# A change to a kernel

A Trainium2 kernel in raw Bass. Each change is traced through the code before it is run; then its result is given, and at the end why.

## The inputs

From the reference program:

~~~python
D_MODEL = 1024
BATCH = 1
SEQ = 512
DEPTH = 1
DEC_BATCH = 1
DEC_SEQ = 64
PAST_LEN = 512
CHUNK = 64
EPS = 1e-6
MIX_W = D_MODEL
SSD_W = MIX_W // 2
S5_W = MIX_W - SSD_W
SSD_HEAD_DIM = 64
SSD_HEADS = SSD_W // SSD_HEAD_DIM
SSD_GROUPS = 2
SSD_STATE = 128
CONV_K = 4
CONV_CH = SSD_W + 2 * SSD_GROUPS * SSD_STATE
S5_GROUP_CH = 16
S5_GROUPS = S5_W // S5_GROUP_CH
S5_STATE = 64
N_PROJ = SSD_W + CONV_CH + SSD_HEADS + S5_W
MEM_LEN = 256
X_HEADS = 4
X_HEAD_DIM = D_MODEL // X_HEADS
N_EXPERT_GROUPS = 4
EXPERTS_PER_GROUP = 8
N_EXPERTS = N_EXPERT_GROUPS * EXPERTS_PER_GROUP
TOP_K_INNER = 2
EXPERT_FF = 256
kernel_name = "hymba_ssd_s5_memxattn_hmoe_stream_step"
~~~

The reference program's inputs, by name, type and shape:

~~~text
x_prompt: float32 [1, 512, 1024]
x_sample: float32 [1, 64, 1024]
cache_conv: float32 [1, 1, 3, 1024]
state_ssd: float32 [1, 1, 8, 64, 128]
state_s5_re: float32 [1, 1, 32, 64]
state_s5_im: float32 [1, 1, 32, 64]
cache_mem_k: float32 [1, 1, 256, 4, 256]
cache_mem_v: float32 [1, 1, 256, 4, 256]
mem_prompt: float32 [1, 256, 1024]
norm_mix: float32 [1, 1024]
w_in: float32 [1, 1024, 2056]
conv_w: float32 [1, 4, 1024]
conv_b: float32 [1, 1024]
dt_bias: float32 [1, 8]
a_log: float32 [1, 8]
d_skip: float32 [1, 8]
ssd_norm: float32 [1, 512]
s5_a_re: float32 [1, 32, 64]
s5_a_im: float32 [1, 32, 64]
s5_log_dt: float32 [1, 32]
s5_b_re: float32 [1, 32, 64, 16]
s5_b_im: float32 [1, 32, 64, 16]
s5_c_re: float32 [1, 32, 16, 64]
s5_c_im: float32 [1, 32, 16, 64]
s5_d: float32 [1, 32, 16]
s5_w_glu: float32 [1, 512, 512]
w_out: float32 [1, 1024, 1024]
norm_x: float32 [1, 1024]
norm_mem: float32 [1, 1024]
w_q: float32 [1, 1024, 1024]
w_k: float32 [1, 1024, 1024]
w_v: float32 [1, 1024, 1024]
w_o: float32 [1, 1024, 1024]
norm_ffn: float32 [1, 1024]
w_router_group: float32 [1, 1024, 4]
b_router_group: float32 [1, 4]
w_router_expert: float32 [1, 1024, 4, 8]
b_router_expert: float32 [1, 4, 8]
w_gate: float32 [1, 32, 1024, 256]
w_up: float32 [1, 32, 1024, 256]
w_down: float32 [1, 32, 256, 1024]
norm_final: float32 [1024]
~~~

## The kernel

This version passes the check below. Parts that the changes do not touch are left out, as marked.

~~~python
from contextlib import ExitStack
import concourse.bass as bass
from concourse import mybir
ALU = mybir.AluOpType
ACT = mybir.ActivationFunctionType
AX = mybir.AxisListType
F32 = mybir.dt.float32
I32 = mybir.dt.int32
U32 = mybir.dt.uint32
P = 128
D = 1024
KD = D // P
NP, NS = 512, 64
T = NP + NS
TOK = [(0, 128), (128, 128), (256, 128), (384, 128), (512, 64)]
NT = len(TOK)
HALF = T // 2
EPS = 1e-6
SSD_W, S5_W = 512, 512
HEADS, HD, NST = 8, 64, 128
CONV_K, CONV_CH = 4, 1024
N_PROJ = 2056
COL_Z, COL_XBC, COL_DT, COL_U = 0, 512, 1536, 1544
GRP, GC, SN = 32, 16, 64
Q8 = 8
NJ = T // Q8
PAIRS = GRP // 2
SUP = NJ // 8
MEM, XH, XD = 256, 4, 256
NG, EG, NE, FF = 4, 8, 32, 256
CW = 256
SLOTS = 6
CONV_COLS = 3 + NP + 3 + NS
# ... lines 34 to 40 stand in the diff
PASSES = -(-T // CAP)
SETS = 5
BODY = 4
SKIP = float(1 << 12)
FAR = -1e30
O_STEP = NT + 2
Q_FILL = {0: [(4, 0), (5, 0)], 1: [(6, 0)], 2: [(7, 0)], 3: [(4, 1)], 4: [(5, 1)], 5: [(6, 1)], 6: [(7, 1)]}
LATE = [4, 0, 1, 2, 3]
BY_PE = [2, 3]
Q_FIRST = [(m, h) for m in range(4) for h in range(2)][1:]
TWO_PI = 6.283185307179586
PI_A, PI_B, PI_C = 6.28125, 0.0019350051879882812, 3.0199159819e-07
MAGIC = 12582912.0
AS_GIVEN = ["x_prompt", "x_sample", "cache_mem_v", "norm_x", "norm_ffn", "norm_final", "w_gate", "w_up", "w_down"]
RETURNED = [("y_prompt", (1, NP, D)), ("y_sample", (1, NS, D)), ("conv", (P, 48)), ("ssd", (2, P, HEADS * HD)),
            ("s5", (P, 64)), ("mem_k", (P, KD * MEM)), ("mem_v", (MEM, D))]
def plan_psum():
    plan = []
    def add(stage, who, *index):
        plan.append((stage, index, who))
    add("u", "dve", 0, 0)
    add("u", "dve", 1, 0)
    add("xss", "act", 0)
    add("u", "dve", 2, 0)
    add("xss", "act", 1)
    add("u", "dve", 3, 0)
    for m in range(4):
        add("u", "dve", m, 1)
    for m in range(4):
        for h in range(2):
            add("z", "act", m, h)
    for b in range(8):
        add("wT", "dve" if b % 2 else "act", b)
    for b in range(8):
        add("v", "dve", b)
    add("dtf", "act")
    add("tap", "act")
    add("dt", "dve")
    for m in range(8):
        for h in range(2):
            add("xbc", "act", m, h)
    for i in range(5):
        if i < 4:
            for g2 in range(2):
                add("y", "act", i, g2)
        if i >= 1:
            for h in range(2):
                add("yT", "dve", i - 1, h)
    for m in range(4):
        for h in range(2):
            add("glu", "act", m, h)
    add("mss", "act")
    def prep(c):
        add("tot", "act", c)
        add("cs", "act", c)
        for hg in range(2):
            add("seg", "act", c, hg)
        add("cb", "dve", c)
        add("xs", "dve", c)
        add("bt", "act", c)
    prep(0)
    for c in range(NT):
        if c + 1 < NT:
            prep(c + 1)
        if c > 0:
            add("yoff", "dve", c)
        add("ydiag", "dve", c)
        add("state", "dve", c)
        if c < 4:
            add("v_mem", "act", c, 0)
            add("v_mem", "act", c, 1)
    for c in range(2):
        add("k_mem", "act", c, 0)
        add("k_mem", "act", c, 1)
    add("ssq", "dve")
    add("k_mem", "act", 2, 0)
    add("k_mem", "act", 2, 1)
    add("rbc", "dve", 0)
    add("rbc", "dve", 1)
    add("k_mem", "act", 3, 0)
# ... lines 121 to 167 left out
def build(nc, a, o):
# ... lines 169 to 178 left out
    with ExitStack() as ctx:
# ... lines 180 to 309 left out
        before = passing.take(NT, NE)
# ... lines 311 to 395 left out
        gx_copied, gy_copied = sem("gather_index_copied"), sem("scatter_index_copied")
# ... lines 397 to 401 left out
        yo_act, yo_dve = sem("rows_by_act"), sem("rows_by_dve")
# ... lines 403 to 477 left out
        def _(sp):
# ... lines 479 to 573 left out
            def rows_scattered(p):
                first = p * (LAST + 1)
                for b in range(2):
                    sp.wait_ge(scattered[b], 16 * (first + LAST + 1) - 16 * b)
                    sp.sem_inc(rows_seen, 1)
# ... lines 579 to 605 left out
        def _(pool):
# ... lines 607 to 654 left out
                if c >= 2:
                    wait_filled(pool, "state", c - 2)
                pool.tensor_tensor(XDE[b][0:L], XDT[b][0:L],
                                   expo[0:L, b, 0:HEADS].unsqueeze(2).to_broadcast([L, HEADS, HD]), ALU.mult)\
                    .then_inc(xde_ready, 1)
            pool.wait_ge(da_ready, 1)
            wait_filled(pool, "xbc", 7, 1)
            spread_decays(1)
            wait_filled(pool, "y", 3, 1)
            spread_decays(0)
            pool.wait_ge(conv_done, 8)
            skip_product(0)
            skip_product(1)
            for c in range(NT):
                decayed_inputs(c)
                if c + 2 < NT:
                    spread_decays(c + 2)
                    skip_product(c + 2)
            for turn_ in range(DEAL):
                step(pool.iota(iot[:, turn_:CAP:DEAL], [[1, CAP // DEAL]], base=turn_ * (CAP // DEAL),
                               channel_multiplier=0))
            step(pool.iota(iot[:, CAP:CAP + NT], [[P, NT]], base=0, channel_multiplier=1))
            step(pool.iota(iot[:, CAP + NT:CAP + 2 * NT], [[2 * P, NT]], base=0, channel_multiplier=2))
            pool.iota(iot[:, CAP + 2 * NT:], [[-1, NE]], base=NE, channel_multiplier=0).then_inc(iota_ready, 1)
            wait_filled(pool, "pv", 2 * NT - 1)
            for b in range(2):
                pool.memset(xg[b][0:XS], 0.0).then_inc(xg_zero, 1)
            pool.wait_ge(xg_zero, 2)
            pool.wait_ge(f_stored[2], 16)
            pool.memset(last_rows, 0.0).then_inc(last_zeroed, 1)
            for i in range(3):
                pool.wait_ge(f_stored[i], 16 * len(range(i, NT, 3)))
            def gather(n, i, p, reused=True):
                b, N = n % 2, NE * p + 2 * i + n
                if reused:
                    pool.wait_ge(turned_x, N - 1)
                    pool.wait_ge(xT_dve, N - 1)
                    pool.sem_inc(waits_done, 1)
                    pool.tensor_copy(cur_x[0:CAP, b:b + 1], idx_x[0:CAP, bass.ds(2 * i + n, 1)]).then_inc(gx_copied, 1)
                    pool.wait_ge(gx_copied, (NE - 2) * p + 2 * i + (n - 1))
                    pool.sem_inc(waits_done, 1)
                    rows_now = cur_x[0:CAP, b:b + 1]
                else:
                    rows_now = idx_x[0:CAP, n:n + 1]
                pool.indirect_dma_start(
                    out=xg[b][0:CAP], out_offset=None, in_=xf_dram[:, :],
                    in_offset=bass.IndirectOffsetOnAxis(ap=rows_now, axis=0),
                    bounds_check=T - 1, oob_is_err=False).then_inc(gathered[b], 16)
            def scatter(n, i, p, reused=True):
                b, N = n % 2, NE * p + 2 * i + n
                if reused:
                    pool.wait_ge(scattered[b], 16 * (NE // 2) * p + 16 * i + 16 * (n // 2) - fewer(b, p))
                    pool.sem_inc(waits_done, 1)
                pool.tensor_copy(cur_y[0:CAP, b:b + 1], idx_y[0:CAP, bass.ds(2 * i + n, 1)]).then_inc(gy_copied, 1)
                pool.wait_ge(gy_copied, N + 1)
                pool.wait_ge(yo_act, N + 2)
                pool.wait_ge(yo_dve, N + 2)
                pool.sem_inc(waits_done, 1)
                pool.indirect_dma_start(
                    out=y2_dram[:, :], out_offset=bass.IndirectOffsetOnAxis(ap=cur_y[0:CAP, b:b + 1], axis=0),
                    in_=yo[b][0:CAP], in_offset=None,
                    bounds_check=2 * T - 1, oob_is_err=False).then_inc(scattered[b], 16)
            def pool_pass(p):
                again = not isinstance(p, int)
                pool.wait_ge(idx_ready, p + 1)
                pool.sem_inc(waits_done, 1)
                for n in range(3):
                    gather(n, 0, p, reused=n >= 2)
                if not again:
                    pool.wait_ge(last_zeroed, 1)
                    pool.indirect_dma_start(
                        out=y2_dram[:, :], out_offset=bass.IndirectOffsetOnAxis(ap=idx_y[0:CAP, NE - 1:NE], axis=0),
                        in_=last_rows, in_offset=None,
                        bounds_check=2 * T - 1, oob_is_err=False).then_inc(zeros_scattered, 16)
                for n in range(3):
                    gather(n + 3, 0, p)
                    scatter(n, 0, p, reused=again or n >= 2)
                with pool.Fori(0, (NE - 6) // 2) as i:
                    for n in range(3, 5):
                        gather(n + 3, i, p)
                        scatter(n, i, p)
                for n in range(NE - 3, NE if again else NE - 1):
                    scatter(n, 0, p)
                for b in range(2):
                    pool.wait_ge(scattered[b], 16 * (NE // 2) * p + 16 * (NE // 2) - 16 * b)
                pool.sem_inc(pass_done, 1)
            pool_pass(0)
            overflow_passes(pool, pool_pass)
        @block.tensor
        def _(pe):
            def claim(*key):
                j = job[key]
                if j >= 8:
                    who, m = rank[j - 8]
                    pe.wait_ge(emptied[who], m)
                return banks[j % 8]
            def turn(out, in_):
                m = in_.shape[0]
                return pe.transpose(out, in_, ident[0:m, 0:m])
            def turn_rows(stage, t, first, L):
                for h in range(2):
                    ps = claim(stage, t, h)
                    if h == 0:
                        pe.wait_ge(normed, first + t + 1)
                    for k in range(4):
                        kk = 4 * h + k
                        m = turn(ps[:, P * k:P * k + L], rows[0:L, t % 3, P * kk:P * (kk + 1)])
                    m.then_inc(filled, 1)
            pe.wait_ge(ident_ready, 1)
            def project_half(stage, c, mt, h, x, await_k=None):
                ps = claim(stage, mt, h)
                for k in range(KD):
                    if await_k is not None:
                        await_k(k)
                    m = pe.matmul(ps[:, 0:HALF], slot(c)[:, k, P * (mt % 2):P * (mt % 2 + 1)],
                                  x[:, k, HALF * h:HALF * (h + 1)], start=(k == 0), stop=(k == KD - 1))
                m.then_inc(filled, 1)
            def project(stage, first_chunk, m0, m1, x):
                for mt in range(m0, m1):
                    c = first_chunk + mt // 2
                    wait_chunk(pe, c)
                    for h in range(2):
                        project_half(stage, c, mt, h, x)
            def x_squares_total(h):
                ps = claim("xss", h)
                pe.wait_ge(x_summed, h + 1)
                pe.matmul(ps[:, 0:HALF], ones[:, :], squares[h][:, 0, :], start=True, stop=True).then_inc(filled, 1)
            def gained_ready(h, k):
                if k == 0:
                    pe.wait_ge(gained_dve, 4 * (h + 1))
                if k == 4:
                    pe.wait_ge(gained_act, 4 * (h + 1))
            def project_u(mt, h):
                if (mt, h) == (0, 0):
                    pe.wait_ge(u_first_loaded, 16)
                else:
                    wait_chunk(pe, CH_U + mt // 2)
                ps = claim("u", mt, h)
                for k in range(KD):
                    if mt == 0:
                        gained_ready(h, k)
                    m = pe.matmul(ps[:, 0:HALF], slot(CH_U + mt // 2)[:, k, P * (mt % 2):P * (mt % 2 + 1)],
                                  gained[h][:, k, :], start=(k == 0), stop=(k == KD - 1))
                m.then_inc(filled, 1)
            project_u(0, 0)
            project_u(1, 0)
            pe.wait_ge(ones_ready, 1)
            x_squares_total(0)
            project_u(2, 0)
            x_squares_total(1)
            project_u(3, 0)
            for mt in range(4):
                project_u(mt, 1)
            pe.wait_ge(consts, 1)
            def x_normed_ready(h):
                return lambda k: pe.wait_ge(x_normed, 8 * h + k + 1)
            wait_chunk(pe, CH_Z)
            for h in range(2):
                project_half("z", CH_Z, 0, h, xT, x_normed_ready(h))
            project("z", CH_Z, 1, 4, xT)
            for b in range(8):
                ps = claim("wT", b)
                if b == 0:
                    pe.wait_ge(R_ready, 1)
                for i in range(4):
                    q, ri = 2 * b + i // 2, i % 2
# ... lines 821 to 1175 left out
            pe.matmul(ps[:, 0:NE], ones[:, :], before[:, NT - 1, :], start=True, stop=False)
            for k in range(2):
                m = pe.matmul(ps[:, 0:NE], ones[0:NS, :], ind[0:NS, NT - 1, k, :], start=False, stop=(k == 1))
            m.then_inc(filled, 1)
            for who in ("act", "dve"):
                pe.wait_ge(emptied[who], count[who])
            def turn_x(pp, b):
                pe.wait_ge(gathered[b], 16 * pp + 16)
                for k in range(4):
                    m = turn(banks[b][:, CAP * k:CAP * (k + 1)], xg[b][0:CAP, 4 + k::KD])
                m.then_inc(turned_x, 1)
            def turn_first(pp, p):
                turn_x(pp, 0)
                for k in range(4):
                    m = turn(banks[1][:, CAP * k:CAP * (k + 1)], xg[0][0:CAP, k::KD])
                m.then_inc(first_turned, 1)
            def gate_up(N, n, i, p, reused=True):
                s, b = set_of(n), n % 2
                gate, up = [w.rearrange("p (k n) -> p k n", k=KD) for w in WSET[s][0:2]]
                pe.wait_ge(xT_act, N + 1)
                pe.wait_ge(xT_dve, N + 1)
                if reused:
                    pe.wait_ge(hid_ready, N)
                for part, (w, done) in enumerate(((gate, gate_done), (up, gu_done))):
                    wait_expert_chunk(pe, part, n, i, p)
                    for j in range(2):
                        for k in range(KD):
                            for half in range(2):
                                cols = slice(HD * half, HD * (half + 1))
                                m = pe.matmul(banks[2 + part][cols, CAP * j:CAP * (j + 1)], w[:, k, j::2][:, cols],
                                              xgT[b][:, k, 0:CAP], start=(k == 0), stop=(k == KD - 1))
                    m.then_inc(done, 1)
            def down_rows(N, n, i, p, reused=True):
                s, b = set_of(n), n % 2
                down = WSET[s][2]
                pe.wait_ge(hid_ready, N + 1)
                wait_expert_chunk(pe, 2, n, i, p)
                if reused:
                    pe.wait_ge(yo_act, N)
                    pe.wait_ge(yo_dve, N)
                for r in range(3):
                    for j in range(2):
                        for blk, quarter in [(0, r), (1, r), (2, r), (r, 3)]:
                            m = pe.matmul(down_block(b, blk, quarter), hid[b][:, j, DB * blk:min(CAP, DB * (blk + 1))],
                                          down[:, D * j + CW * quarter:D * j + CW * (quarter + 1)],
                                          start=(j == 0), stop=(j == 1))
                    if r > 0:
                        m.then_inc(dn_done, 1)
            def pe_pass(p):
                again = not isinstance(p, int)
                N0 = NE * p
                if again:
                    pe.wait_ge(oh_ready, p + NT)
                    for t in range(NT):
                        m = slot_table(banks[0], t)
                    m.then_inc(slots_filled, 1)
                pe.wait_ge(idx_ready, p + 1)
                turn_first(N0 // 2 if not again else p * (NE // 2), p)
                gate_up(N0, 0, 0, p, reused=again)
                turn_x(p * (NE // 2), 1)
                if not again:
                    pe.wait_ge(last_chosen, 1)
                    for t, (t0, L) in enumerate(TOK):
                        m = turn(banks[6 + t // 4][0:CAP, t0 % 512:t0 % 512 + L], last_oh[0:L, t, :])
                    m.then_inc(last_turned, 1)
                down_rows(N0, 0, 0, p, reused=again)
                if not again:
                    pe.wait_ge(last_copied, 2)
                gate_up(N0 + 1, 1, 0, p)
                turns = (NE - 4) // BODY
                with pe.Fori(0, turns) as i:
                    for n in range(2, 2 + BODY):
                        turn_x(p * (NE // 2) + i * (BODY // 2) + n // 2, n % 2)
                        if n == 2:
                            down_rows(N0 + i * BODY + 1, BODY + 1, i - 1, p)
                        else:
                            down_rows(N0 + i * BODY + (n - 1), n - 1, i, p)
                        gate_up(N0 + i * BODY + n, n, i, p)
                for n in range(NE - 2, NE):
                    turn_x(p * (NE // 2) + n // 2, n % 2)
                    down_rows(N0 + n - 1, n - 1, 0, p)
                    gate_up(N0 + n, n, 0, p)
                down_rows(N0 + NE - 1, NE - 1, 0, p)
            pe_pass(0)
            overflow_passes(pe, pe_pass)
            pe.wait_ge(diag_ready, 2)
            pe.wait_ge(yo_act, NE + 1)
            pe.wait_ge(yo_dve, NE + 1)
            for n, t in enumerate(LATE):
                t0, L = TOK[t]
                gated = t in BY_PE
                for h in range(2):
                    if n == 4 and h == 0:
                        pe.wait_ge(mix_read, 2)
                    ps, cols = banks[(2 * n + h) % 8], slice(512 * h, 512 * (h + 1))
                    m = pe.matmul(ps[0:L, :], last_mix[:, t0:t0 + L], last_rows[:, cols], start=True, stop=not gated)
                    if gated:
                        if h == 0:
                            pe.wait_ge(y2_loaded[t], 16)
                        for k in range(2):
                            m = pe.matmul(ps[0:L, :], diag[:, k, t, :], y2[t][:, k, cols], start=False, stop=(k == 1))
                    m.then_inc(y2_mixed, 1)
        @block.scalar
        def _(act):
            act.dma_start(s5p[:, :, :].rearrange("p k q -> p (k q)"), a["s5_cols"]).then_inc(par_loaded, 16)
            act.dma_start(cols[:, :], a["cols"]).then_inc(cols_loaded, 16)
            act.dma_start(s5d[:, :], a["s5_d"]).then_inc(par_loaded, 16)
            def copy_out(dst, src, *key, scale=1.0, func=ACT.Copy):
                act.activation(dst, src, func, scale=scale).then_inc(emptied["act"], 1)
            def rstd(n):
                L = norm_len(n)
                act.wait_ge(ms_ready, n + 1)
                act.activation(stat[0:L, n, 16:17], stat[0:L, n, 15:16], ACT.Sqrt).then_inc(rstd_ready, 1)
            def turned(stage, t, dst, t0, L):
                for h in range(2):
                    ps = wait_filled(act, stage, t, h)
                    copy_out(dst[:, 4 * h:4 * h + 4, t0:t0 + L], ps[:, :].rearrange("p (k l) -> p k l", k=4)[:, :, 0:L])
            asks = [0]
            def small(out, in_, func, scale=1.0, last=True):
                if last:
                    asks[0] += 1
                act.activation(out, in_, func, scale=scale).then_inc(small_done, 1)
            def square_x(h):
                for k0 in (0, 4):
                    act.wait_ge(xT_loaded[2 * h + k0 // 4], 16)
                    act.activation(squares[h][:, k0:k0 + 4, :], xT[:, k0:k0 + 4, HALF * h:HALF * (h + 1)], ACT.Square)\
                        .then_inc(x_squared, 1)
            def gain_x(h):
                act.wait_ge(xT_loaded[2 * h + 1], 16)
                for k in range(4, 8):
                    act.activation(gained[h][:, k, :], xT[:, k, HALF * h:HALF * (h + 1)], ACT.Copy,
                                   scale=vecT[:, k, 9:10]).then_inc(gained_act, 1)
            def root(dst, src):
                act.activation(dst, src, ACT.Sqrt, scale=1.0 / D, bias=eps_col[:, :]).then_inc(emptied["act"], 1)
            act.wait_ge(small_ask, 1)
            small(s5s[:, 0, :], s5p[:, 2, :], ACT.Exp)
            act.wait_ge(cols_loaded, 16)
            gain_x(0)
            act.wait_ge(small_ask, 2)
            small(s5s[:, 3, :], s5s[:, 1, :], ACT.Exp)
            square_x(0)
            act.wait_ge(small_ask, 3)
            act.activation(s5s[:, 8, :], s5s[:, 7, :], ACT.Sin)
            small(s5s[:, 9, :], s5s[:, 7, :], ACT.Sin, scale=0.5)
            gain_x(1)
            square_x(1)
            act.wait_ge(s5_loaded, 16 * S5_LOADS)
            act.activation(c_t[:, 1], c_t[:, 0], ACT.Copy, scale=-1.0).then_inc(c_ready, 1)
            act.activation(c_t[:, 2], c_t[:, 2], ACT.Copy, scale=-1.0).then_inc(c_ready, 1)
            act.wait_ge(ident_ready, 1)
            for h in range(2):
                ps = wait_filled(act, "xss", h)
                root(x_rms[:, h, :], ps[:, 0:HALF])
            wait_emptied(act, "u", 3, 1)
            for k in range(Q8 // 2, Q8):
                regroup_u(act, k)
            for mt in range(4):
                for h in range(2):
                    ps = wait_filled(act, "z", mt, h)
                    copy_out(mix[:, mt, HALF * h:HALF * (h + 1)], ps[:, 0:HALF], func=ACT.Silu)
            for b in range(0, 8, 2):
                ps = wait_filled(act, "wT", b)
                copy_out(WT[:, 2 * b:2 * b + 2].rearrange("p q r n -> p (q r n)"), ps[:, :])
            ps = wait_filled(act, "dtf")
            for t, (t0, L) in enumerate(TOK):
                p0, c0 = 32 * (t % 4), P * (t // 4)
                m = act.activation(dtT[:, t0:t0 + L], ps[p0:p0 + HEADS, c0:c0 + L], ACT.Copy)
            m.then_inc(emptied["act"], 1)
            ps = wait_filled(act, "tap")
            for part in range(4):
                m = act.activation(tap[0:32, 4 * part:4 * part + 4, :].rearrange("p k c -> p (k c)"),
# ... lines 1347 to 1518 left out
            def act_expert(pp, b, last=False, reused=True, first_pass=False, less=0):
# ... lines 1520 to 1537 left out
                act.activation(out[0:CAP, 0:512], banks[4 + 2 * b][0:CAP, :], ACT.Copy).then_inc(yo_act, 1)
            def act_pass(p):
                first = p * (LAST + 1)
                again = not isinstance(p, int)
                copy_x(first, 0)
                less = 16 if again else 0
                for b in range(2):
                    act_expert(first, b, reused=again, first_pass=not again, less=less)
# ... lines 1546 to 1548 left out
                for b in range(2):
                    act_expert(first + LAST, b, last=(b == 1), first_pass=not again, less=less)
            act.sem_inc(yo_act, 1)
# ... lines 1552 to 1562 left out
        def _(dve):
# ... lines 1564 to 2068 left out
            def dve_rows(n, i, p, reused=True):
# ... lines 2070 to 2078 left out
                dve.tensor_copy(out[0:CAP, 2 * CW:3 * CW], banks[5 + 2 * b][0:CAP, 0:CW]).then_inc(yo_dve, 1)
# ... lines 2080 to 2105 left out
            def dve_pass(p):
                first = p * (LAST + 1)
                again = not isinstance(p, int)
                if again:
# ... lines 2110 to 2120 left out
                if not again:
                    x.then_inc(idx_ready, 1)
                y = dve.tensor_scalar(idx_y[0:CAP, :], table[0:CAP, NE:2 * NE], SKIP, None, ALU.add)
                if again:
# ... lines 2125 to 2129 left out
                for n in range(2):
                    turn_half(n + 1, 0, p, 0, reused=again or n > 0)
                    if n == 0 and not again:
# ... lines 2133 to 2135 left out
                    dve_rows(n, 0, p, reused=again)
# ... lines 2137 to 2149 left out
            dve.sem_inc(yo_dve, 1)
# ... lines 2151 to 2255 left out
~~~

## The check

Each version is built for the chip and then run in the instruction-level simulator with its race detector on. The run must end, and the outputs must be finite and agree with the reference within bounds. A version can fail by a data race, a semaphore race, a deadlock, NaN or inf, wrong values, a read of memory that it has not written, or a refusal by the build. The simulator fills memory that was never written with NaN and refuses most reads of bytes that still belong to an earlier tile.

## Change 1, to the kernel above

~~~diff
--- before.py
+++ after.py
@@ -34,7 +34,7 @@
 CONV_OUT = CONV_COLS - 3
 SAMPLE_COL = NP + 3
 XC = [0, 128, 256, 384, SAMPLE_COL]
-CAP = 80
+CAP = 65
 DEAL = 5 if CAP % 5 == 0 else 4
 DB = 32
 XS = 96
~~~

### Trace

1. The diff has one hunk.
   - `CAP = 80` becomes `CAP = 65`.
   - Derived values: `PASSES` goes from 8 to 9 (576/65 rounded up). `DEAL` stays 5, since 65 % 5 = 0, and `CAP // DEAL` goes from 16 to 13.
   - Places touched include `iot`, `idx_x`/`idx_y` rows, `cur_x`/`cur_y`, `xg`, `xgT`, `hid`, `yo`, `last_rows`, `last_oh`, column offsets in PSUM banks 0 to 3, and rows in banks 4 to 7. `DB = 32` and `XS = 96` are unchanged.

2. Does the iota still fill every slot once? `iot[:, turn_:CAP:DEAL]` with turn_ = 0 names columns 0, 5, ..., 60, which is 13 columns with values 0 to 12. Turn 2 names 2, 7, ..., 62 with base 26. Turn 4 names 4, 9, ..., 64 with values 52 to 64. The pattern `[[1, CAP // DEAL]]` also has 13 elements, so shapes agree and 0..64 occur exactly once. The next iota begins at `CAP` = 65 with `NT` columns, then 70, then 75 onward with `base=NE`. There is no hole and no overlap.

3. Do the gathers see unwritten rows? `pool.memset(xg[b][0:XS], 0.0)` writes rows 0..95, and the gather writes `xg[b][0:CAP]`, rows 0..64, skipping out-of-range indices. `turn_x` reads `xg[b][0:CAP, 4 + k::KD]`, rows 0..64, all inside the zeroed range. Each DMA adds 16 to `gathered[b]`; the Trainium skill's DMA page says the total is 16 whatever the engine count, so 65 rows instead of 80 leave `16 * pp + 16` valid.

4. Transposes: the outputs are `banks[b][:, CAP * k:CAP * (k + 1)]`, columns 0:65, 65:130, 130:195, 195:260, or 1040 bytes, inside one 2 KiB bank. The start byte 260 is a multiple of 4, which is what fp32 needs. `ident[0:m, 0:m]` follows m = 65.

5. Gate and up: `banks[2 + part][cols, CAP * j:CAP * (j + 1)]` uses columns 0:65 and 65:130. For j = 0 both halves run k = 0..7 interleaved, but partitions 0..63 and 64..127 are different quadrants, so their start flags do not clear one another. The j = 1 start clears bits only after j = 0 is complete; data stay.

6. Down: does block 2 survive? `hid[b][:, j, DB * blk:min(CAP, DB * (blk + 1))]` gives 0:32, 32:64, 64:65. The last is one stationary column, hence one output row. It is nonempty, so all three blocks remain legal; a CAP of 64 would have emptied it. With r = 2 the list is (0,2), (1,2), (2,2), (2,3). Could (2,2) and (2,3) share a bank and quadrant, so that the second start spoils the first sum? `down_block` is left out. That placement does not depend on how many rows a block has so far as the printed lines show, and the row count alone changed from 16 to 1. The Trainium skill on PSUM says clearing rounds up to the 32-partition quadrant, so 1 row and 16 rows clear the same quadrant. No new conflict follows.

7. Evacuation: `banks[4 + 2 * b][0:CAP, :]` and `banks[5 + 2 * b][0:CAP, 0:CW]` read rows 0..64. Blocks 0..2 wrote 0..31, 32..63 and 64. Each row read was written. The copies of quarter 3 stand in left-out lines.

8. Last expert: `last_oh[0:L, t, :]` is turned into `banks[6 + t // 4][0:CAP, ...]`, 65 partitions; t = 4 lands in bank 7 columns 0:64. The closing matmul contracts `last_mix` with `last_rows`, whose declarations are left out.

9. Semaphore counts use `NE`, `LAST`, `BODY` and p, none derived from CAP. In pass 0, scatter N = 0 waits for `yo_act` 2: one standing `act.sem_inc(yo_act, 1)` plus one expert. At N = 30 it waits for 32, and expert 30 brings it there. No value shifts.

10. Can an expert hold more than 65 tokens? Two of 32 experts for each of 576 tokens gives a mean of 36. A larger expert goes to `overflow_passes`, and 9 × 65 = 585 covers 576. In such a pass `scatter` covers experts up to 31 (`NE if again`), waits on `scattered[b]` with `fewer(b, p)`, and PE rebuilds the table through `slot_table`. The printed waits scale with p, so an additional pass has its own counts. `overflow_passes` itself is left out.

11. Space shrinks with CAP; nothing grows.

12. Weighing: the riskiest new access is the one-row third block of `down_rows`, closed by `min(CAP, DB * (blk + 1))` = 65 and the matching `[0:CAP]` reads. The residual doubt is an unseen fixed row count or a first use of an overflow pass. The forecast is a pass.

Verdict before the run: it passes the check (chance of passing: 81 in 100).

### Result

The version deadlocked.

~~~text
DeadlockException: Deadlock detected!
simulate(): machine quiescent with 19 timeline(s) still parked — deadlock:
  core 0 I-434: parked on SemWait { wait: SyncWait { sync_type: semaphore, id: 247, ant_name: Some("down_done"), wait_mode: sem_ge_reg, wait_value: None, wait_reg: Some("SP_tmp_431") }, receive_overhead_ns: 0 }
  core 0 I-4559: parked on SemWait { wait: SyncWait { sync_type: semaphore, id: 235, ant_name: Some("gathered0"), wait_mode: sem_ge_reg, wait_value: None, wait_reg: Some("PE_tmp_4556") }, receive_overhead_ns: 29 }
  core 0 I-5764: parked on SemWait { wait: SyncWait { sync_type: semaphore, id: 237, ant_name: Some("scattered0"), wait_mode: sem_ge_reg, wait_value: None, wait_reg: Some("Activation_tmp_5761") }, receive_overhead_ns: 8 }
  core 0 I-7225: parked on SemWait { wait: SyncWait { sync_type: semaphore, id: 237, ant_name: Some("scattered0"), wait_mode: sem_ge_reg, wait_value: None, wait_reg: Some("DVE_tmp_7222") }, receive_overhead_ns: 7 }
[cut]
~~~

## Trying a fix

The shown part of the message has PE parked on `gathered0`, Activation and DVE on `scattered0`, SP on `down_done`, all with register counts; it is cut before any Pool line. `CAP = 65` likely sends an expert into the overflow passes. Pass 0 scatters only `NE - 1` = 31 experts, so `gy_copied` stands at 31. In pass 1 the first `scatter` has N = 32: its copy makes 32, but `wait_ge(gy_copied, N + 1)` wants 33. Pool stops after gathers 0 to 3; the others starve. Steps 9 and 10 missed this. The wait must count one less in later passes, as `fewer` likely does for `scattered`. Likewise PE's closing `NE + 1` waits cover pass 0 alone, so an overflow pass must await its own last evacuation before banks are reused.

~~~diff
--- before.py
+++ after.py
@@ -707,5 +707,5 @@
                     pool.sem_inc(waits_done, 1)
                 pool.tensor_copy(cur_y[0:CAP, b:b + 1], idx_y[0:CAP, bass.ds(2 * i + n, 1)]).then_inc(gy_copied, 1)
-                pool.wait_ge(gy_copied, N + 1)
+                pool.wait_ge(gy_copied, N + 1 if isinstance(p, int) else N)
                 pool.wait_ge(yo_act, N + 2)
                 pool.wait_ge(yo_dve, N + 2)
@@ -1257,4 +1257,7 @@
                     gate_up(N0 + n, n, 0, p)
                 down_rows(N0 + NE - 1, NE - 1, 0, p)
+                if again:
+                    pe.wait_ge(yo_act, N0 + NE + 1)
+                    pe.wait_ge(yo_dve, N0 + NE + 1)
             pe_pass(0)
             overflow_passes(pe, pe_pass)
~~~

Before pass p there are 32p - 1 copies, so the copy of expert N brings `gy_copied` to exactly N, and the patched wait passes only after it. The added PE waits ask for the same counts as the last scatter, which needs nothing further from PE. The main risk is a second fault in the left-out overflow code, such as a wrong `less` or `fewer`, that the deadlock hid. A pass is more likely than not. Chance of passing: 66 in 100.

The patched version passed the check.

The pass confirms that pass 1's first `scatter` no longer stops Pool; the patched version was not run on a chip. `overflow_passes` is not printed, so the try inferred that an overflow pass ran. Both hunks act only where `p` is not an int, and added waits cannot lift a hang, so the run bears that inference out. The `gy_copied` hunk cures the hang and keeps `CAP = 65`. No run tested the two PE waits alone, so their need is not proven. They stand at the end of each overflow pass, so PE's next work comes after that pass's last evacuation. The remark on `fewer` guessed at a left-out line.

## Why change 1 failed

A wait's count must be reachable from the increments that earlier passes leave and those that can still come while it waits. The fault comes from using `NE * p + 2 * i + n` as the base for `gy_copied`, which credits each earlier pass with NE copies, while `range(NE - 3, NE if again else NE - 1)` leaves expert 31 of pass 0 to `last_rows`. The kernel with `CAP = 80` has the same wait and passed, so it did not reach a `scatter` of pass 1 in the check. A chip taking pass 1 would hang too: the Trainium skill on debugging hangs lists unsatisfiable semaphore waits as a cause.

The trace in hindsight. Step 10 went wrong. It quoted `NE if again`, then held that "The printed waits scale with p, so an additional pass has its own counts." The thresholds were never compared with the increments that pass 0 leaves behind. Nor do all the printed waits scale with p: `pe.wait_ge(yo_act, NE + 1)` and its `yo_dve` twin, after `overflow_passes`, do not.

The neighbouring counter `gx_copied` shows the care that was missing here: it uses `(NE - 2) * p`, matching 30 copies per pass.

Step 9 is true in saying no value shifts with CAP, but it traced `yo_act` only and pass 0 only. A smaller CAP can change which passes run, not the constants. Step 10's mean of 36 tokens says nothing about the largest expert.

Step 12 therefore ranked the one-row block of `down_rows` as the riskiest access and left the overflow pass as a residual doubt. The column and row ranges in steps 2 to 5 recount correctly.

To carry over. When a change may let a conditional extra pass run, as a smaller capacity does here, count each semaphore's increments in the first pass against the base that the next pass's waits assume, above all where the first pass skips an item.
